# A change to a kernel

A Trainium2 kernel in Tile. Each change is traced through the code before it is run; then its result is given, and at the end why.

## The inputs

From the reference program:

~~~python
D_MODEL = 1024
BATCH = 1
SEQ = 512
DEPTH = 1
MIX_WIDTH = 512
FOX_HEAD_DIM = 64
FOX_HEADS = MIX_WIDTH // FOX_HEAD_DIM
FOX_BLOCK = 128
HGRN_KEY_DIM = 64
HGRN_HEADS = MIX_WIDTH // HGRN_KEY_DIM
HGRN_VAL_DIM = MIX_WIDTH // HGRN_HEADS
HGRN_CHUNK = 64
RWKV_HEAD_DIM = 64
RWKV_HEADS = MIX_WIDTH // RWKV_HEAD_DIM
RWKV_DECAY_RANK = 64
RWKV_ICLR_RANK = 64
RWKV_VRES_RANK = 32
RWKV_GATE_RANK = 128
RWKV_LN_EPS = 64e-5
N_BRANCH = 3
D_FF = 2816
CONV_WIDTH = 3
NORM_EPS = 1e-6
MASK_VALUE = -1e30
LOG_FLOOR = 1e-30
FOX_SIZES = (MIX_WIDTH, MIX_WIDTH, MIX_WIDTH, FOX_HEADS)
HGRN_SIZES = (MIX_WIDTH, MIX_WIDTH, MIX_WIDTH, MIX_WIDTH)
RWKV_SIZES = (MIX_WIDTH, MIX_WIDTH, MIX_WIDTH, RWKV_DECAY_RANK, RWKV_ICLR_RANK, RWKV_GATE_RANK)
GATE_SIZES = (D_MODEL, D_MODEL, D_MODEL)
GROUP_SIZES = (sum(FOX_SIZES), sum(HGRN_SIZES), sum(RWKV_SIZES), sum(GATE_SIZES))
N_IN = sum(GROUP_SIZES)
kernel_name = 'hybrid_fox_hgrn2_rwkv7_block'
_first_inputs = setup_inputs
~~~

The reference program's inputs, by name, type and shape:

~~~text
x: float32 [1, 512, 1024]
c: float32 [1, 1024]
w_ada: float32 [1, 1024, 6144]
b_ada: float32 [1, 6144]
norm1_g: float32 [1, 1024]
norm2_g: float32 [1, 1024]
w_in: float32 [1, 1024, 8456]
fox_b_f: float32 [1, 8]
fox_q_gain: float32 [1, 64]
fox_k_gain: float32 [1, 64]
hgrn_lb: float32 [1, 512]
hgrn_o_gain: float32 [1, 64]
rwkv_mu: float32 [1, 1792]
rwkv_w0: float32 [1, 512]
rwkv_w2: float32 [1, 64, 512]
rwkv_a0: float32 [1, 512]
rwkv_a2: float32 [1, 64, 512]
rwkv_g2: float32 [1, 128, 512]
rwkv_k_k: float32 [1, 512]
rwkv_k_a: float32 [1, 512]
rwkv_r_k: float32 [1, 8, 64]
rwkv_ln_w: float32 [1, 512]
rwkv_ln_b: float32 [1, 512]
rwkv_vres_down: float32 [0, 1024, 32]
rwkv_vres_mu: float32 [0, 32]
rwkv_v0: float32 [0, 512]
rwkv_v2: float32 [0, 32, 512]
w_branch: float32 [1, 3, 512, 1024]
w_out: float32 [1, 1024, 1024]
w_up: float32 [1, 1024, 5632]
conv_w: float32 [1, 3, 5632]
conv_b: float32 [1, 5632]
w_down: float32 [1, 2816, 1024]
~~~

## The kernel

This version passes the check below. Parts that the changes do not touch are left out, as marked.

~~~python
import math
from contextlib import ExitStack
import concourse.bass as bass
import concourse.tile as tile
from concourse import mybir
from concourse._compat import with_exitstack
F32 = mybir.dt.float32
F32R = mybir.dt.float32r
I32 = mybir.dt.int32
AF = mybir.ActivationFunctionType
ALU = mybir.AluOpType
AX = mybir.AxisListType
PSUM = bass.MemoryType.PSUM
DRAM = bass.MemoryType.DRAM
D, S, W, DFF = 1024, 512, 512, 2816
FOX0, HG0, RW0, GA0 = 0, 1544, 3592, 5384
EXPM = math.exp(-0.5)
CONST_COLS = [("ident", 128), ("gmask0", 128), ("gmask1", 128), ("bones", 128),
              ("hind32", 32), ("half16", 2), ("half32", 2), ("id64", 64), ("sel8", 8), ("i16", 256), ("causal", 512)]
CONST_OFF, _o = {}, 0
for _n, _w in CONST_COLS:
    CONST_OFF[_n] = (_o, _o + _w)
    _o += _w
NCONST = _o
LEVELS = (1, 2, 4, 8, 16, 32)
ROWS = [("b_ada", 48), ("norm1_g", 8), ("norm2_g", 8), ("rwkv_mu", 14), ("rwkv_w0", 4), ("rwkv_a0", 4),
        ("rwkv_k_k", 4), ("rwkv_k_a", 4), ("rwkv_r_k", 4), ("rwkv_ln_w", 4), ("rwkv_ln_b", 4),
        ("hgrn_lb", 4), ("fox_q_gain", 1), ("fox_k_gain", 1), ("hgrn_o_gain", 1), ("fox_b_f", 1)]
ROW_OFF, _o = {}, 0
for _n, _w in ROWS:
    ROW_OFF[_n] = _o
    _o += _w
NROWS = _o
NFIRST = 56
@with_exitstack
def block_kernel(ctx: ExitStack, tc: tile.TileContext, I, out, dbg=None, upto=99):
    nc = tc.nc
    sync, v, s, g, pe = nc.sync, nc.vector, nc.scalar, nc.gpsimd, nc.tensor
    P = 128
    cp = ctx.enter_context(tc.tile_pool(name="c", bufs=1))
    hp = ctx.enter_context(tc.tile_pool(name="h", bufs=1))
    wp = ctx.enter_context(tc.tile_pool(name="w", bufs=3))
    bp = ctx.enter_context(tc.tile_pool(name="b", bufs=1))
    dp = ctx.enter_context(tc.tile_pool(name="d", bufs=1, space=DRAM))
    psm = ctx.enter_context(tc.tile_pool(name="psm", bufs=3, space=PSUM))
    psb = ctx.enter_context(tc.tile_pool(name="psb", bufs=5, space=PSUM))
    NP2 = 66
    WB = (3, 6, 6)
    LO_POOL = 3
    ET = mybir.EngineType
    MAN = None
    LAT = (0.7, 2.0)
    MORDER = (1, 0, 2)
    cnt = [0]
    def nm(n):
        cnt[0] += 1
        return f"{n}_{cnt[0]}"
    def T2(n, shape=(P, 512), dt=F32):
        return bp.tile(list(shape), dt, tag="p2", bufs=NP2, name=nm(n))
    def small(n, shape, bufs=2):
        return bp.tile(list(shape), F32, tag="sm_" + n, bufs=bufs, name=nm(n))
    clk = [0.0]
    def mm(o, lhsT, rhs, start=True, stop=True):
        n = rhs.free_size() if hasattr(rhs, "free_size") else math.prod(rhs.shape[1:])
        if rhs.dtype == F32R:
            clk[0] += n / 2400
        else:
            half = (0.5 if lhsT.shape[0] <= 64 else 1.0) * (0.25 if math.prod(lhsT.shape[1:]) <= 32 else 1.0)
            clk[0] += half * max(0.17, n / 600)
        return pe.matmul(o, lhsT=lhsT, rhs=rhs, start=start, stop=stop)
    def transpose(o, i, idn):
        clk[0] += 0.11 if i.shape[0] > 64 else 0.07
        pe.transpose(o, i, idn)
    avail = {}
    def need(*keys):
        for k in keys:
            while k not in avail:
                yield None
        t = max(avail[k][0] for k in keys) - clk[0]
        if t > 0:
            yield t
        return [avail[k][1] for k in keys]
    def post(key, val, lat=0.0):
        avail[key] = (clk[0] + lat, val)
    def run(streams):
        live = [[gen, 0.0, False] for gen in streams]
        while live:
            done = False
            for st in live:
                if st[1] > clk[0] + 1e-9:
                    continue
                c0, n0 = clk[0], len(avail)
                try:
                    lat = next(st[0])
                except StopIteration:
                    live.remove(st)
                    done = True
                    break
                if lat is None and c0 == clk[0] and n0 == len(avail):
                    continue
                lat = lat or 0.0
                st[1] = clk[0] + (lat * LAT[0] + LAT[1] if lat else 0.0)
                done = True
                break
            if not done:
# ... lines 106 to 108 left out
    def PSM():
        return psm.tile([P, 512], F32, tag="mm", name=nm("mm"))
    def PSB():
        return psb.tile([P, 512], F32, tag="br", name=nm("br"))
    def dump(name, ap_sb, ap_dram):
        if dbg is not None and name in dbg:
            sync.dma_start(ap_dram(dbg[name]), ap_sb)
    def bc(ap, axis, shape):
        return ap.unsqueeze(axis).broadcast_to(list(shape))
    def as3(t, b):
        return t.rearrange("p (a b) -> p a b", b=b)
    ET = mybir.EngineType
    if MAN:
        ctx.enter_context(tc.manual_schedule(engines=MAN))
    con = cp.tile([P, NCONST], F32, name="con")
    lmask = cp.tile([P, 6, 64], I32, name="lmask")
    last = {}
    def behind(key, emit):
        if key in last:
            with tc.issue_after(last[key]):
                r = emit()
        else:
            r = emit()
        last[key] = r.ins
        return r
    def first_dma(o, i):
        behind("dma", lambda: sync.dma_start(o, i))
    crow = cp.tile([8, P], F32, name="crow")
    first_dma(crow, I["c"].rearrange("l (a b) -> (l a) b", b=P))
    first_dma(con[:, 0:P], I["consts"][:, 0:P])
    def K(n):
        a, b = CONST_OFF[n]
        return con[:, a:b]
    ident = K("ident")
    neghalf = cp.tile([P, 64], F32, name="neghalf")
    g.memset(neghalf, -0.5)
    ones = cp.tile([P, P], F32, name="ones")
    g.memset(ones, 1.0)
    cols = cp.tile([P, NROWS], F32, name="cols")
    def C(n, j=0, k=1):
        o = ROW_OFF[n] + j
        return cols[:, o:o + k]
    def load_rows(names, first):
        q = first_dma if first else g.dma_start
        rows = T2("rows", [P, P])
        if not first:
            g.memset(rows, 0.0)
        base = 0 if first else NFIRST
        for n, w in names:
            o = ROW_OFF[n] - base
            src = I[n]
            if n == "fox_b_f":
                q(rows[o:o + 1, 0:8], src)
            elif w == 1:
                for hh in range(2):
                    q(rows[o:o + 1, hh * 64:hh * 64 + 64], src)
            else:
                src = src.rearrange("l (a b) -> (l a) b", b=128) if n != "rwkv_r_k" else src.rearrange(
                    "l (a e) d -> (l a) (e d)", e=2)
                q(rows[o:o + w, :], src)
        return rows
    def put_rows(rows, first):
        a, b = (0, NFIRST) if first else (NFIRST, NROWS)
        ps = PSB()
        pe.transpose(ps[:, 0:b - a], rows[0:b - a, :], ident[0:b - a, 0:b - a])
        v.tensor_copy(cols[:, a:b], ps[:, 0:b - a])
    modc = cp.tile([P, 48], F32, name="modc")
    def ada_load(j, start=False):
        raws = []
        for k in range(8):
            raw = T2("ada")
            (first_dma if start else sync.dma_start)(raw, I["w_ada"][0, k * P:(k + 1) * P, j * 512:(j + 1) * 512])
            raws.append(raw)
        return raws
    rows1 = load_rows(ROWS[2:], False)
    ada_raw = {2: ada_load(2, True)}
    rows0 = load_rows(ROWS[:2], True)
    ada_raw[0] = ada_load(0, True)
    xt = [[T2("x") for _ in range(2)] for _ in range(4)]
    for tt in range(4):
        for hf in range(2):
            first_dma(xt[tt][hf], I["x"][0, tt * P:(tt + 1) * P, hf * 512:(hf + 1) * 512])
    ada_raw[3] = ada_load(3, True)
    w_in = I["w_in"][0]
    first_tiles = [RW0 + 12 * P, RW0 + 4 * P, RW0]
    fraw = []
    for c0 in first_tiles:
        raw = wp.tile([P, 4, P], F32, tag="raw", bufs=WB[0], name=nm("raw"))
        first_dma(raw, w_in[0:512, c0:c0 + P].rearrange("(k p) n -> p k n", p=P))
        fraw.append(raw)
    ada_raw[1] = ada_load(1, True)
    for i, c0 in enumerate(first_tiles):
        raw = wp.tile([P, 4, P], F32, tag="raw", bufs=WB[0], name=nm("raw"))
        first_dma(raw, w_in[512:1024, c0:c0 + P].rearrange("(k p) n -> p k n", p=P))
        fraw.append(raw)
    first_dma(con[:, P:], I["consts"][:, P:])
    first_dma(lmask, I["masks"].rearrange("p (a b) -> p a b", b=64))
    ps0 = PSB()
    pe.transpose(ps0[:, 0:8], crow, ident[0:8, 0:8])
    ccol = small("ccol", [P, 8], 1)
    v.tensor_copy(ccol, ps0[:, 0:8])
    cs = small("cs", [P, 8], 1)
    s.activation(cs, ccol, AF.Sigmoid)
    v.tensor_tensor(out=cs, in0=cs, in1=ccol, op=ALU.mult)
    cb = cp.tile([P, 8, 32], F32, name="cb")
    v.tensor_copy(cb, bc(cs, 2, [P, 8, 32]))
    sel = cp.tile([P, 1], F32, name="sel")
    v.tensor_reduce(out=sel, in_=ident.rearrange("p (a b) -> p a b", b=32)[:, :, 0], axis=AX.X, op=ALU.add)
    def ada_put(j, ps):
        v.tensor_tensor(out=modc[:, 4 * j:4 * j + 4], in0=ps[:, 0:4], in1=C("b_ada", 4 * j, 4), op=ALU.add)
    def ada_first(j):
        ps = PSM()
        for k in range(8):
            q = k % 4
            mm(ps[32 * q:32 * q + 32, :], cb[:, k, :], ada_raw[j][k], k < 4, k >= 4)
        part = T2("adap")
        s.activation(part, ps, AF.Copy)
        ps = PSM()
        for q in range(4):
            last["ada"] = mm(ps[:, q:q + 1], part[:, q * P:(q + 1) * P], sel).ins
        ada_put(j, ps)
    def rstd_of(ss, n, eps, dst, w):
        g.tensor_scalar(out=dst, in0=ss, scalar1=1.0 / n, scalar2=eps, op0=ALU.mult, op1=ALU.add)
        g.tensor_tensor(out=dst, in0=dst, in1=neghalf[:, :w], op=ALU.pow)
    hhi = hp.tile([P, 8, 512], F32R, tag="hhi", name="hhi")
    hlo = hp.tile([P, 8, 512], F32R, tag="hlo", name="hlo")
    def normed(xs):
        ss = small("ss", [P, 2], 4)
        for hf in range(2):
            junk = T2("junk")
            last["sq"] = s.activation(junk, xs[hf], AF.Square, accum_out=ss[:, hf:hf + 1]).ins
        v.tensor_tensor(out=ss[:, 0:1], in0=ss[:, 0:1], in1=ss[:, 1:2], op=ALU.add)
        r = small("r", [P, 1], 4)
        rstd_of(ss[:, 0:1], D, 1e-6, r, 1)
        pair = []
        for hf in range(2):
            t = T2("xn")
            last["xn"] = v.tensor_scalar_mul(t, xs[hf], r).ins
            pair.append(t)
        return pair
    def modulation(sc, gname, sc_j, ks):
        v.scalar_tensor_tensor(out=sc[:, ks], in0=modc[:, sc_j + ks.start:sc_j + ks.stop], scalar=1.0,
                               in1=C(gname, ks.start, ks.stop - ks.start), op0=ALU.add, op1=ALU.mult)
    def turned(xn, tts, k):
        ps = PSB()
        for i, tt in enumerate(tts):
            pe.transpose(ps[:, i * P:(i + 1) * P], xn[tt][k // 4][:, (k % 4) * P:(k % 4 + 1) * P], ident)
        return ps
    def modulated(ps, tts, k, sc, sh_j, hi, lo):
        n = len(tts) * P
        tsl = slice(tts[0] * P, tts[0] * P + n)
        hf32 = T2("hf")
        last["mod"] = s.activation(hf32[:, :n], ps[:, :n], AF.Identity, bias=modc[:, sh_j + k:sh_j + k + 1], scale=sc[:, k:k + 1]).ins
        last["hi"] = v.tensor_copy(hi[:, k, tsl], hf32[:, :n]).ins
        v.tensor_tensor(out=lo[:, k, tsl], in0=hf32[:, :n], in1=hi[:, k, tsl].bitcast(F32), op=ALU.subtract)
    nld = [0]
    def split(raw, shape, leng):
        hi = wp.tile(list(shape), F32R, tag="whi", bufs=WB[1], name=nm("whi"))
        lo = wp.tile(list(shape), F32R, tag="wlo", bufs=WB[2], name=nm("wlo"))
        s.activation(hi, raw, AF.Copy)
        (g if leng == "g" else v).tensor_tensor(out=lo, in0=raw, in1=hi.bitcast(F32), op=ALU.subtract)
        return hi, lo
    def load(src, r0, nr, c0, ncol):
        nld[0] += 1
        sh = [P, nr // P, ncol]
        raw = wp.tile(sh, F32, tag="raw", bufs=WB[0], name=nm("raw"))
        sync.dma_start(raw, src[r0:r0 + nr, c0:c0 + ncol].rearrange("(k p) n -> p k n", p=P))
        return split(raw, sh, "g" if nld[0] % LO_POOL == 0 else "v")
    def load4(src, c0, hf):
        hi, lo = load(src, hf * 512, 512, c0, P)
        return [(hi[:, k, :], lo[:, k, :]) for k in range(4)]
    def load8(src, c0):
        return load4(src, c0, 0) + load4(src, c0, 1)
    def mm3(ps, lh, ll, rh, rl, first, last):
        mm(ps, lh, rh, first, False)
        mm(ps, lh, rl, False, False)
        mm(ps, ll, rh, False, last)
    ALLT = list(range(4))
    put_rows(rows0, True)
    ada_first(2)
    ada_first(0)
    xn = [normed(xt[tt]) for tt in range(4)]
    tps = [turned(xn, ALLT, k) for k in range(4)]
    sc1 = small("sc1", [P, 8], 1)
    modulation(sc1, "norm1_g", 8, slice(0, 4))
    for k in range(4):
        modulated(tps[k], ALLT, k, sc1, 0, hhi, hlo)
    fw = []
    for i, raw in enumerate(fraw[:3]):
        with tc.issue_after(last["sq"]), tc.issue_after(last["hi" if i else "xn"]):
            hi, lo = split(raw, [P, 4, P], "v")
        fw.append([(hi[:, k, :], lo[:, k, :]) for k in range(4)])
    fps = []
    ada_first(3)
    tps = [turned(xn, ALLT, k) for k in range(4, 8)]
    ada_first(1)
    modulation(sc1, "norm1_g", 8, slice(4, 8))
    for k in range(4, 8):
        modulated(tps[k - 4], ALLT, k, sc1, 0, hhi, hlo)
    for i in range(3):
        fps.append(PSM())
        for k in range(4):
            mm3(fps[i], fw[i][k][0], fw[i][k][1], hhi[:, k, :], hlo[:, k, :], k == 0, False)
        with tc.issue_after(last["hi"]), tc.issue_after(last["mod"]):
            hi, lo = split(fraw[3 + i], [P, 4, P], "v")
        fw[i] += [(hi[:, k, :], lo[:, k, :]) for k in range(4)]
    with tc.issue_after(last["ada"]):
        put_rows(rows1, False)
    for k in range(8):
        dump("h", hhi[:, k, :].bitcast(F32), lambda d: d[k * P:(k + 1) * P, :])
    HS = [slice(0, 64), slice(64, 128)]
    def chunk_tokens(src, dst):
        ps = PSB()
        for tt in range(4):
            transpose(ps[:, tt * P:(tt + 1) * P], src[:, tt * P:(tt + 1) * P], ident)
        for par in range(2):
            pv = ps[HS[par]].rearrange("p (c e b) -> p c e b", e=2, b=64)
            for hh in range(2):
                for d in dst:
                    s.activation(d(hh, par), pv[:, :, hh, :], AF.Copy)
    def chunk_channels(src):
        ps = PSB()
        for i in range(4):
            transpose(ps[:, i * P:(i + 1) * P], src[:, 2 * i:2 * i + 2, :].rearrange("p a b -> p (a b)"), ident)
        pv = ps.rearrange("p (i e t) -> p i e t", e=2, t=64)
        return [(hh, par, pv[HS[par], :, hh, :]) for hh in range(2) for par in range(2)]
    def by_par(t, hh, par):
        return t[HS[hh]].rearrange("p (i two t) -> p i two t", two=2, t=64)[:, :, par, :]
    def head_rstd(pss, n, eps, dst):
        v.tensor_scalar(out=dst, in0=pss, scalar1=1.0 / n, scalar2=eps, op0=ALU.mult, op1=ALU.add)
        g.tensor_tensor(out=dst, in0=dst, in1=neghalf[:, :dst.shape[-1]], op=ALU.pow)
    def head_spread(rn):
        rnx = T2("rnx")
        v.tensor_copy(as3(rnx, 64), bc(rn, 2, [P, 8, 64]))
        return rnx
    def head_bcast(rnx):
        psr = PSB()
        for tt in range(4):
            transpose(psr[:, tt * P:(tt + 1) * P], rnx[:, tt * P:(tt + 1) * P], ident)
        return psr
    def head_sums(sqs, sums=None):
        n = len(sqs) * P
        ps = PSB()
        for i, sq in enumerate(sqs):
            for q in range(4):
                mm(ps[32 * q:32 * q + 32, i * P:(i + 1) * P], ones[:, 0:32] if sums else K("hind32"), sq[:, q * P:(q + 1) * P])
        t = T2("hs")
        v.tensor_copy(t[:, :n], ps[:, :n])
        yield 0.6
        ps = PSB()
# ... lines 359 to 365 left out
    omlb = small("omlb", [P, 4])
    v.tensor_tensor(out=lbm, in0=C("hgrn_lb", 0, 4), in1=C("hgrn_lb", 0, 4), op=ALU.subtract)
    s.activation(lbe, lbm, AF.Exp)
    v.reciprocal(lbr, lbe)
    v.tensor_tensor(out=lbr, in0=lbr, in1=lbe, op=ALU.mult)
    v.tensor_tensor(out=lb, in0=lbr, in1=lbr, op=ALU.subtract)
    v.tensor_scalar(out=omlb, in0=lb, scalar1=-1.0, scalar2=1.0, op0=ALU.mult, op1=ALU.add)
    def split_y(y):
        hi, lo = T2("yhi", dt=F32R), T2("ylo", dt=F32R)
        s.activation(hi, y, AF.Copy)
        g.tensor_tensor(out=lo, in0=y, in1=hi.bitcast(F32), op=ALU.subtract)
        return hi, lo
    def hgrn(gi):
        sig, q = yield from need(("hf", gi), ("hq", gi))
        gate = T2("gate")
        v.tensor_scalar(out=gate, in0=sig, scalar1=omlb[:, gi:gi + 1], scalar2=lb[:, gi:gi + 1],
# ... lines 382 to 399 left out
        fa = T2("fta")
        for li, m in enumerate(LEVELS):
            ps = PSB()
            for c in range(8):
# ... lines 404 to 417 left out
        V = T2("V", [P, 8, 64])
# ... lines 419 to 423 left out
        ps = PSB()
# ... lines 425 to 433 left out
        ps = PSB()
        for c in range(8):
            for hh in range(2):
                o = ps[HS[hh], c * 64:(c + 1) * 64]
                if c > 0:
                    mm(o, qf[HS[hh], c * 64:(c + 1) * 64], mt[HS[hh], c, :], True, False)
                mm(o, a[HS[hh], c, :], V[HS[hh], c, :], c == 0, True)
        osq = T2("osq")
        s.activation(osq, ps, AF.Square)
# ... lines 443 to 447 left out
        on = T2("on", [P, 8, 64])
# ... lines 449 to 457 left out
    def hgrn_evac(n, gi, ps):
        if n == "hf":
            t = T2("sig")
            s.activation(t, ps, AF.Sigmoid)
        elif n == "hi":
            t = T2("vi")
            s.activation(t, ps, AF.Copy)
        else:
            t, sg = T2(n), T2("sg")
# ... lines 467 to 472 left out
    ncum = dp.tile([2, 8, 512], F32, name="ncum")
# ... lines 474 to 476 left out
    g.memset(wf, 0.0)
    s.dma_start(wf[:, :, 0:8], w_in[:, 1536:1544].rearrange("(k p) n -> p k n", p=P))
    def fox_decay():
        ps = PSB()
        for ip, part in enumerate((hhi, hlo)):
            for k in range(8):
                q = k % 4
                mm(ps[32 * q:32 * q + 32, :], wf[:, k, :], part[:, k, :].bitcast(F32), ip == 0 and k < 4,
                   ip == 1 and k >= 4)
        fp = T2("fp")
        s.activation(fp, ps, AF.Copy)
        yield 1.0
        ps = PSB()
# ... lines 490 to 497 left out
        yield 2.0
        v.scalar_tensor_tensor(out=z, in0=z, scalar=0.0, in1=nz, op0=ALU.min, op1=ALU.subtract)
        one = T2("one", [8, 512])
        g.memset(one, 1.0)
# ... lines 502 to 507 left out
    def fox_evac(n, gi, ps):
        raw = T2(n)
        s.activation(raw, ps, AF.Copy)
        post((n, gi), raw, 1.0)
    def fox(gi):
        rn = small("qkr", [P, 2, 4, 2])
# ... lines 514 to 522 left out
        QK = []
# ... lines 524 to 541 left out
        ps = PSB()
        for tt in range(4):
            transpose(ps[:, tt * P:(tt + 1) * P], vc[:, tt * P:(tt + 1) * P], ident)
        V = T2("fv")
        s.activation(V, ps, AF.Copy)
        yield 1.5
        y = T2("yf")
        for tt in range(4):
            n = (tt + 1) * P
            PTs, Ls = [], []
            for hh in range(2):
                QT, KT = QK[hh], QK[2 + hh]
                ps = PSB()
                mm(ps[:, :n], QT[:, tt * P:(tt + 1) * P], KT[:, :n])
                L = T2("L")
# ... lines 557 to 574 left out
            for hh in range(2):
# ... lines 576 to 578 left out
                PT = T2("PT")
                if hh:
                    s.activation(PT[:, :n], pt[:, :n], AF.Copy)
                else:
                    v.tensor_copy(PT[:, :n], pt[:, :n])
# ... lines 584 to 586 left out
            for st in range(tt + 1):
                for hh in range(2):
                    mm(psy[HS[hh], 0:P], V[:, st * P + hh * 64:st * P + hh * 64 + 64], PTs[hh][:, st * P:(st + 1) * P],
                       st == 0, st == tt)
            s.activation(y[:, tt * P:n], psy[:, 0:P], AF.Copy)
            yield 0.0
        yield 0.5
# ... lines 594 to 596 left out
    for n in ("rwkv_w2", "rwkv_a2"):
        raw, hi, lo = T2("w2", [64, 512]), T2("w2h", dt=F32R), T2("w2l", [64, 512], F32R)
        sync.dma_start(raw, I[n][0])
        for hh in range(2):
            s.activation(hi[HS[hh]], raw, AF.Copy)
# ... lines 602 to 605 left out
    ones64 = cp.tile([P, 64], F32, name="ones64")
# ... lines 607 to 611 left out
    def rwkv_evac(n, j, ps):
        t = T2(n)
        s.activation(t, ps, AF.Identity, scale=omu[:, j:j + 1], bias=0.0)
        v.scalar_tensor_tensor(out=t[:, 1:], in0=ps[:, :511], scalar=C("rwkv_mu", j), in1=t[:, 1:],
                               op0=ALU.mult, op1=ALU.add)
        lat = 1.8
        if n == "rwa":
            s.activation(t[0:64, :], t[0:64, :], AF.Tanh)
            lat = 2.5
        if n == "rg":
            s.activation(t, t, AF.Sigmoid)
            lat = 2.5
        if n == "rwa":
            ll = []
            for hh in range(2):
                st = T2("lst", dt=F32R)
                s.activation(st[0:64], t[HS[hh]], AF.Copy)
                tz = t[0:64]
                if hh:
                    tz = T2("tz", [64, 512])
                    v.tensor_copy(tz, t[64:128])
                v.tensor_tensor(out=st[64:128], in0=tz, in1=st[0:64].bitcast(F32), op=ALU.subtract)
                ll.append(st)
            t, lat = ll, 5.0
        post((n, j % 4 if j < 12 else 0), t, lat)
    def f2(ap):
        return ap.rearrange("p a b -> p (a b)")
    def dview(t, off, dims):
        flat = t if len(t.shape) == 1 else t.rearrange("a b -> (a b)")
        base = flat[0:1]
        return bass.AP(base.tensor, base.offset + off, dims)
    def rwkv_a(gi):
# ... lines 644 to 647 left out
        def lowrank(ps, i):
            mm(ps, w2s[i][0][:, gs], L1[i], True, False)
            mm(ps, w2s[i][1][:, gs], L1[i][0:64, :], False, True)
# ... lines 651 to 658 left out
        sq = T2("ksq")
        s.activation(sq, kx, AF.Square, scale=C("rwkv_k_k", gi))
# ... lines 661 to 689 left out
        AR, BK = [], []
        for hf in range(2):
# ... lines 692 to 702 left out
        rk = T2("rk")
        v.scalar_tensor_tensor(out=rk, in0=rx, scalar=C("rwkv_r_k", gi), in1=kx, op0=ALU.mult, op1=ALU.mult)
        yield 3.0
        G, BT = [[None, None], [None, None]], []
        Ld = T2("Ld", [P, 8, 64])
        for hf in range(2):
            for hh in range(2):
                hs = HS[hh]
                ps = PSB()
                for cl in range(4):
                    mm(ps[:, cl * P:(cl + 1) * P], f2(BK[hf][hs, cl]), f2(AR[hf][hs, cl]))
                G[hh][hf] = T2("G", [P, 4, 128])
                s.activation(Ld[hs, hf * 4:hf * 4 + 4, :], as3(ps, 128)[hs, :, 0:64], AF.Copy)
                v.tensor_tensor(out=G[hh][hf], in0=as3(ps, 128), in1=bc(K(f"gmask{hh}"), 1, [P, 4, P]), op=ALU.mult)
                yield 0.0
        d1 = dp.tile([8 * 8320], F32, tag="d1", bufs=2, name=nm("d1"))
# ... lines 719 to 723 left out
        XZ = T2("XZ", [64, 2, 16, 16])
        X = XZ[:, 0, :, :]
        g.tensor_copy(X.rearrange("p i j -> p (i j)"), K("i16")[0:64, :])
        yield 1.0
        psk = PSB()
        mm(psk, K("bones"), rk)
        bv = T2("bv")
        v.tensor_tensor(out=bv, in0=psk, in1=vx, op=ALU.mult)
        yield 0.0
        for hh in range(2):
# ... lines 734 to 737 left out
            bt = T2("BT", [P, 8, 64])
            s.activation(bt, as3(ps, 64), AF.Copy)
            BT.append(bt)
            yield 0.0
        yield 4.0
        for st in range(15):
            n, w = 15 - st, st + 1
            v.tensor_tensor(out=tmp[:, 0:n, 0:w], in0=bc(lam[:, st, st + 1:], 2, [64, n, w]),
                            in1=bc(X[:, st, 0:w], 1, [64, n, w]), op=ALU.mult)
            v.tensor_tensor(out=X[:, st + 1:, 0:w], in0=X[:, st + 1:, 0:w], in1=tmp[:, 0:n, 0:w], op=ALU.subtract)
            yield 0.5
        g.tensor_copy(XZ[:, 1, :, :], X.rearrange("p i j -> p j i"))
        d2 = dp.tile([2, 8 * 2048], F32, tag="d2", bufs=2, name=nm("d2"))
# ... lines 751 to 754 left out
        UV = [T2("UV", [P, 4, 2, 64]) for _ in range(2)]
        MV = [T2("MV", [P, 4, 2, 64]) for _ in range(2)]
# ... lines 757 to 759 left out
        Q = [slice(32 * q, 32 * q + 32) for q in range(4)]
# ... lines 761 to 765 left out
        ps = PSB()
# ... lines 767 to 769 left out
        Y16 = T2("Y16", [P, 8, 32])
        s.activation(Y16, ps[:, 0:256].rearrange("p (c j) -> p c j", j=32), AF.Copy)
        yield 0.6
        ps = PSB()
# ... lines 774 to 778 left out
        XZ32 = T2("XZ32", [P, 2, 8, 32])
        v.tensor_tensor(out=XZ32, in0=XZ16, in1=ps.rearrange("p (x c j) -> p x c j", x=2, j=32), op=ALU.subtract)
        yield 0.8
        Z64 = T2("Z64", [P, 8, 64])
        v.tensor_tensor(out=Z64.rearrange("p c (b j) -> p c b j", b=2), in0=bc(XZ32[:, 1], 2, [P, 8, 2, 32]),
                        in1=K("half32").unsqueeze(1).unsqueeze(3).broadcast_to([P, 8, 2, 32]), op=ALU.mult)
        ps = PSB()
# ... lines 786 to 789 left out
        for hh in range(2):
            s.activation(Y32[Q[2 * hh + 1]], ps[Q[2 * hh + 1], 0:256].rearrange("p (c j) -> p c j", j=32), AF.Copy)
        yield 0.8
        ps = PSB()
# ... lines 794 to 796 left out
        for hh in range(2):
            v.tensor_scalar(out=Z64[Q[2 * hh], :, 32:64], in0=ps[Q[2 * hh], 0:256].rearrange("p (c j) -> p c j", j=32),
                            scalar1=-1.0, scalar2=0.0, op0=ALU.mult, op1=ALU.add)
            for hf in range(2):
                s.activation(G[hh][hf][HS[hh], :, 0:64], AR[hf][HS[hh], :, 0, :], AF.Copy)
        post(("A", gi), (G, BT, AR, UV, MV, Z64, wc, bv), 1.2)
        yield 0.0
    def rwkv_b(gi):
# ... lines 805 to 808 left out
        for c in range(8):
            hf, cl = c // 4, c % 4
            uv, mv = UV[c % 2][:, c // 2], MV[c % 2][:, c // 2]
            ps = PSB()
            for hh in range(2):
                ho = HS[1 - hh]
                if c > 0:
                    mm(ps[HS[hh], 0:64], G[hh][hf][:, cl, 0:64], mv[:, hh, :])
                else:
                    mm(ps[HS[hh], 0:64], G[hh][hf][ho, cl, 0:64], uv[ho, hh, :])
            xs = xst[:, cl, 0, :]
            v.tensor_copy(xs, ps[:, 0:64])
            if 0 < c < 7:
                for hh in range(2):
# ... lines 823 to 825 left out
            for hh in range(2):
                mm(ps[HS[hh], 64:128], Z64[HS[hh], c, :], xs[HS[hh], :])
            for hh in range(2):
                v.tensor_scalar(out=uv[HS[hh], hh, :], in0=ps[HS[hh], 64:128], scalar1=-1.0, scalar2=0.0,
# ... lines 830 to 843 left out
            for hh in range(2):
                hs = HS[hh]
                o = ps[hs, 192:256]
                if c > 0:
                    mm(o, AR[hf][hs, cl, 1, :], mv[hs, hh, :], True, False)
                mm(o, G[hh][hf][:, cl, 64:128], uv[:, hh, :], c == 0, True)
            s.activation(ot[:, c, :], ps[:, 192:256], AF.Copy)
            yield 0.3
        post(("chained", gi), None)
        sm = small("gsum", [P, 8])
        v.tensor_reduce(out=sm, in_=ot, axis=AX.X, op=ALU.add, negate=True)
        v.tensor_scalar(out=sm, in0=sm, scalar1=1.0 / 64, scalar2=0.0, op0=ALU.mult, op1=ALU.add)
        xc = T2("gxc", [P, 8, 64])
        v.tensor_tensor(out=xc, in0=ot, in1=bc(sm, 2, [P, 8, 64]), op=ALU.add)
        yield 2.0
        sq = T2("gsq", [P, 8, 64])
        s.activation(sq, xc, AF.Square)
        yield 0.7
        vr = small("gvar", [P, 8])
        v.tensor_reduce(out=vr, in_=sq, axis=AX.X, op=ALU.add)
        head_rstd(vr, 64, 64e-5, vr)
        yield 1.5
# ... lines 866 to 881 left out
    mg = []
    def proj(c0, evac, *arg, after=None):
        def compute(w):
            ps = PSM()
            for k in range(8):
                mm3(ps, w[k][0], w[k][1], hhi[:, k, :], hlo[:, k, :], k == 0, k == 7)
                yield 0.0
            evac(*arg, ps)
        return lambda: load8(w_in, c0), compute, after
    def gate_evac(key, ps):
        t = T2("gt")
        s.activation(t, ps, AF.Sigmoid)
        post(key, t)
    def ysplit(i):
        def compute(_):
            for k in range(4):
                y, = yield from need(("y", i, k))
                hi, lo = T2("yhi", dt=F32R), T2("ylo", dt=F32R)
                s.activation(hi, y, AF.Copy)
                (g if k % 2 else v).tensor_tensor(out=lo, in0=y, in1=hi.bitcast(F32), op=ALU.subtract)
                post(("ys", i, k), (hi, lo))
        return lambda: None, compute, [("y", i, k) for k in range(4)]
    mhl, wo = [], []
    wo_raw = []
    def wo_load(k):
        def compute(_):
            for q in range(2):
                wo_raw.append(T2("wo"))
                sync.dma_start(wo_raw[-1], I["w_out"][0, k * P:(k + 1) * P, q * 512:(q + 1) * 512])
            yield 0.0
        return lambda: None, compute, [("gate", MORDER[2], k)]
    def wo_split(k):
        def compute(_):
            for q in range(2):
                raw = wo_raw[2 * k + q]
                hi, lo = T2("wohi", dt=F32R), T2("wolo", dt=F32R)
                s.activation(hi, raw, AF.Copy)
                (g if q else v).tensor_tensor(out=lo, in0=raw, in1=hi.bitcast(F32), op=ALU.subtract)
                wo.append((hi, lo))
            yield 0.0
        return lambda: None, compute, [("gate", MORDER[2], 7)]
    def merge(i, mt, first, final):
        def compute(w):
            whi, wlo = w
            y = []
            for k in range(4):
                y += yield from need(("ys", i, k))
            ps = PSM()
            for k in range(4):
                mm3(ps, whi[:, k, :], wlo[:, k, :], y[k][0], y[k][1], k == 0, k == 3)
                yield 0.0
            gt, = yield from need(("gate", i, mt))
            if first:
                mg.append(T2("mg"))
                v.tensor_tensor(out=mg[mt], in0=ps, in1=gt, op=ALU.mult)
            else:
                v.tensor_tensor(out=gt, in0=ps, in1=gt, op=ALU.mult)
                (v if final else g).tensor_tensor(out=mg[mt], in0=mg[mt], in1=gt, op=ALU.add)
            if final:
                hi, lo = T2("mhi", dt=F32R), T2("mlo", dt=F32R)
                s.activation(hi, mg[mt], AF.Copy)
                v.tensor_tensor(out=lo, in0=mg[mt], in1=hi.bitcast(F32), op=ALU.subtract)
                mhl.append((hi, lo))
        return lambda: load(I["w_branch"][0, i], 0, 512, mt * P, P), compute, [("y", i, k) for k in range(4)] + [("gate", i, mt)]
    def ada_stream():
        yield 60.0
        for j in (6, 7, 8, 9, 4, 5, 10, 11):
            raws = ada_load(j)
            acc = T2("adac")
            yield 3.0
            for k in range(8):
                if k == 0:
                    v.tensor_scalar(out=acc, in0=raws[k], scalar1=cs[:, 0:1], scalar2=0.0, op0=ALU.mult, op1=ALU.add)
                else:
                    v.scalar_tensor_tensor(out=acc, in0=raws[k], scalar=cs[:, k:k + 1], in1=acc, op0=ALU.mult, op1=ALU.add)
                yield 3.0
            if 6 <= j < 10:
                pss = yield from head_sums([acc], "ones32")
                v.tensor_tensor(out=modc[:, 4 * j:4 * j + 4], in0=pss[:, 0, :, 0], in1=C("b_ada", 4 * j, 4), op=ALU.add)
            else:
                bb = T2("bb")
                sync.dma_start(bb, I["b_ada"][0:1, j * 512:(j + 1) * 512].partition_broadcast(P)[:, 0, :])
                ps = PSB()
                mm(ps, ones, acc)
                dst = (gt1 if j < 6 else gt2)[j % 2]
                v.tensor_tensor(out=dst, in0=ps, in1=bb, op=ALU.add)
            yield 3.0
    def big(jobs):
        def pick():
            for i, job in enumerate(jobs):
                if all(k in avail for k in job[2]):
                    del jobs[i]
                    return job, job[0]()
            return None
        nxt = None
        while jobs or nxt:
            if nxt is None:
                nxt = pick()
            if nxt is None:
                yield None
                continue
            cur, nxt = nxt, pick()
            yield from cur[0][1](cur[1])
            yield 0.0
    def proj_rest(i, n, j):
        def compute(_):
            for k in range(4):
                w = fw[i][4 + k]
                mm3(fps[i], w[0], w[1], hhi[:, 4 + k, :], hlo[:, 4 + k, :], False, k == 3)
                yield 0.0
            rwkv_evac(n, j, fps[i])
        return lambda: None, compute, []
    jobs = [proj_rest(0, "rwa", 12), proj_rest(1, "rk", 4), proj_rest(2, "rr", 0)]
    for gi in range(4):
        def gate(n):
            return [(n, gi - 1)] if gi else []
        for n, j in (("rk", 4 + gi), ("rr", gi), ("rv", 8 + gi))[0 if gi else 2:]:
            jobs.append(proj(RW0 + j * P, rwkv_evac, n, j, after=gate("rwkv_a")))
        for n, o in (("hf", 512), ("hq", 0), ("hi", 1024), ("hg", 1536)):
            jobs.append(proj(HG0 + o + gi * P, hgrn_evac, n, gi, after=gate("hgrn")))
        if gi == 0:
            jobs.append(proj(RW0 + 13 * P, rwkv_evac, "rg", 13, after=[]))
        for n, o in (("fq", 0), ("fk", 512), ("fv", 1024)):
            jobs.append(proj(FOX0 + o + gi * P, fox_evac, n, gi, after=gate("fox")))
    first, late = True, [("fox", 3)]
    for i in MORDER:
        jobs.append(ysplit(i))
        for mt in range(8):
            jobs.append(proj(GA0 + i * D + mt * P, gate_evac, ("gate", i, mt), after=late))
            if i == MORDER[2]:
                jobs.append(wo_load(mt))
        late = late + [("y", i, k) for k in range(4)]
        for mt in range(8):
            if i == MORDER[2]:
                jobs.append(wo_split(mt))
            jobs.append(merge(i, mt, first, i == MORDER[2]))
        first = False
    def each(f):
        for gi in range(4):
            post((f.__name__, gi), None)
            yield from f(gi)
    def foxes():
        yield from fox_decay()
        yield from each(fox)
    run([each(rwkv_b), each(rwkv_a), each(hgrn), foxes(), ada_stream(), big(jobs)])
    for k in range(8):
        dump("mg", mg[k], lambda d: d[k * P:(k + 1) * P, :])
    x1 = [mg[2 * tt:2 * tt + 2] for tt in range(4)]
    for tt in range(4):
        for hf in range(2):
            sync.dma_start(x1[tt][hf], I["x"][0, tt * P:(tt + 1) * P, hf * 512:(hf + 1) * 512])
    h2 = [hp.tile([P, 8, 512], F32R, tag=n, name="h2" + n) for n in ("hhi", "hlo")]
    sc2 = small("sc2", [P, 8], 1)
    modulation(sc2, "norm2_g", 32, slice(0, 8))
    xn = [None] * 4
    def out_mm(ps, tt, q, k):
        tsl = slice(tt * P, (tt + 1) * P)
        mm3(ps, mhl[k][0][:, tsl], mhl[k][1][:, tsl], wo[2 * k + q][0], wo[2 * k + q][1], k == 0, k == 7)
    def out_evac(ps, tt, q):
        t = T2("t1")
        v.tensor_tensor(out=t, in0=ps, in1=gt1[q], op=ALU.mult)
        xs = x1[tt][q]
        (v if tt == 3 else g).tensor_tensor(out=xs, in0=xs, in1=t, op=ALU.add)
        if q == 1:
            xn[tt] = normed(x1[tt])
    def norm_half(i):
        tts = [2 * i, 2 * i + 1]
        for k in range(8):
            ps = turned(xn, tts, k)
            hf32 = T2("hf")
            tsl = slice(i * 256, i * 256 + 256)
            s.activation(hf32[:, 0:256], ps[:, 0:256], AF.Identity, bias=modc[:, 24 + k:25 + k], scale=sc2[:, k:k + 1])
            v.tensor_copy(h2[0][:, k, tsl], hf32[:, 0:256])
            (g if k % 2 else v).tensor_tensor(out=h2[1][:, k, tsl], in0=hf32[:, 0:256], in1=h2[0][:, k, tsl].bitcast(F32),
                                              op=ALU.subtract)
    tiles = [(tt, q) for tt in range(4) for q in range(2)]
    pss = [PSM() for _ in range(3)]
    for k in range(8):
        for ps, (tt, q) in zip(pss, tiles):
            out_mm(ps, tt, q, k)
    for ps, (tt, q) in zip(pss, tiles):
        out_evac(ps, tt, q)
    for i, (tt, q) in enumerate(tiles[3:]):
        ps = PSM()
        for k in range(8):
            out_mm(ps, tt, q, k)
# ... lines 1068 to 1070 left out
    for tt in range(4):
# ... lines 1072 to 1076 left out
    cw = cp.tile([P, 4, 44], F32, name="cw")
    ps = PSB()
# ... lines 1079 to 1082 left out
    def up_mm(w, ps, tsl):
        for k in range(8):
            mm3(ps[:, tsl], w[k][0], w[k][1], h2[0][:, k, tsl], h2[1][:, k, tsl], k == 0, k == 7)
    begun = []
    for jj in (0, 22, 1):
        begun.append((load8(w_up, jj * P), PSM()))
        up_mm(*begun[-1], slice(0, 256))
    norm_half(1)
    for b in begun:
        up_mm(*b, slice(256, 512))
    ACT = []
    for j in range(22):
        us = []
        for part in range(2):
# ... lines 1097 to 1099 left out
            else:
                w = load8(w_up, jj * P)
                ps = PSM()
                up_mm(w, ps, slice(0, 512))
            u = T2("u")
# ... lines 1105 to 1112 left out
        ahi, alo = T2("ahi", dt=F32R), T2("alo", dt=F32R)
        s.activation(ahi, us[0], AF.Copy)
        v.tensor_tensor(out=alo, in0=us[0], in1=ahi.bitcast(F32), op=ALU.subtract)
        ACT.append((ahi, alo))
    acc = [PSM() for _ in range(3)] + [PSB() for _ in range(5)]
    w_down = I["w_down"][0]
    KT = 19
    def down_mm(k, q, tt, w):
        tsl = slice(tt * P, (tt + 1) * P)
        mm3(acc[tt * 2 + q], ACT[k][0][:, tsl], ACT[k][1][:, tsl], w[0][:, 0, :], w[1][:, 0, :], k == 0, k == 21)
    for k in range(KT):
        for q in range(2):
# ... lines 1125 to 1129 left out
        for tt in range(4):
# ... lines 1131 to 1158 left out
    for mm in LEVELS:
        masks.append((s_ // (2 * mm) == t_ // (2 * mm)) & (t_ % (2 * mm) >= mm) & (s_ % (2 * mm) < mm))
    return np.ascontiguousarray(con), np.ascontiguousarray(np.concatenate(masks, axis=1).astype(np.int32))
_INS = ['x', 'c', 'w_ada', 'b_ada', 'norm1_g', 'norm2_g', 'w_in', 'fox_b_f', 'fox_q_gain', 'fox_k_gain',
# ... lines 1163 to 1165 left out
def kernel(**inputs):
    import numpy as _np
    import concourse.bacc as _bacc
    import concourse.tile as _tile
    from concourse import mybir as _mybir
    from concourse.bass_utils import run_bass_kernel_spmd as _run
    nc = _bacc.Bacc("TRN2", target_bir_lowering=False, num_devices=1)
    arrays, aps = {}, {}
    feeds = {n: _np.ascontiguousarray(inputs[n]) for n in _INS}
    feeds["consts"], feeds["masks"] = _constants(_np)
    for name, a in feeds.items():
        arrays[f"in_{name}_dram"] = a
        aps[name] = nc.dram_tensor(f"in_{name}_dram", a.shape, _mybir.dt.from_np(a.dtype), kind="ExternalInput").ap()
    out = nc.dram_tensor("out_0_dram", (1, S, D), F32, kind="ExternalOutput").ap()
    with _tile.TileContext(nc) as tc:
        block_kernel(tc, aps, out)
    r = _run(nc, [arrays], core_ids=[0])
    return r.results[0]["out_0_dram"]
~~~

## The check

Each version is built for the chip and then run in the instruction-level simulator with its race detector on. The run must end, and the outputs must be finite and agree with the reference within bounds. A version can fail by a data race, a semaphore race, a deadlock, NaN or inf, wrong values, a read of memory that it has not written, or a refusal by the build. The simulator fills memory that was never written with NaN and refuses most reads of bytes that still belong to an earlier tile. Tile gives a tile its slot at its first write; tiles of one tag take their slots in the order in which the code first writes them, while other ready work may be reordered; a deadlock over slots is found when the kernel is built.

## Change 1, to the kernel above

~~~diff
--- before.py
+++ after.py
@@ -46,6 +46,8 @@
     psb = ctx.enter_context(tc.tile_pool(name="psb", bufs=5, space=PSUM))
     NP2 = 66
     WB = (3, 6, 6)
+    NF = 3
+    FIRST = [RW0 + 12 * P, RW0 + 4 * P, RW0, RW0 + 8 * P]
     LO_POOL = 3
     ET = mybir.EngineType
     MAN = None
@@ -183,24 +185,22 @@
     rows1 = load_rows(ROWS[2:], False)
     ada_raw = {2: ada_load(2, True)}
     rows0 = load_rows(ROWS[:2], True)
-    ada_raw[0] = ada_load(0, True)
     xt = [[T2("x") for _ in range(2)] for _ in range(4)]
     for tt in range(4):
         for hf in range(2):
             first_dma(xt[tt][hf], I["x"][0, tt * P:(tt + 1) * P, hf * 512:(hf + 1) * 512])
-    ada_raw[3] = ada_load(3, True)
+    ada_raw[0] = ada_load(0, True)
     w_in = I["w_in"][0]
-    first_tiles = [RW0 + 12 * P, RW0 + 4 * P, RW0]
+    first_tiles = FIRST[:NF]
     fraw = []
-    for c0 in first_tiles:
-        raw = wp.tile([P, 4, P], F32, tag="raw", bufs=WB[0], name=nm("raw"))
-        first_dma(raw, w_in[0:512, c0:c0 + P].rearrange("(k p) n -> p k n", p=P))
-        fraw.append(raw)
-    ada_raw[1] = ada_load(1, True)
-    for i, c0 in enumerate(first_tiles):
-        raw = wp.tile([P, 4, P], F32, tag="raw", bufs=WB[0], name=nm("raw"))
-        first_dma(raw, w_in[512:1024, c0:c0 + P].rearrange("(k p) n -> p k n", p=P))
-        fraw.append(raw)
+    for hf in range(2):
+        for c0 in first_tiles:
+            raw = T2("fraw", [P, 4, P])
+            first_dma(raw, w_in[hf * 512:hf * 512 + 512, c0:c0 + P].rearrange("(k p) n -> p k n", p=P))
+            fraw.append(raw)
+        if hf == 0:
+            ada_raw[3] = ada_load(3, True)
+            ada_raw[1] = ada_load(1, True)
     first_dma(con[:, P:], I["consts"][:, P:])
     first_dma(lmask, I["masks"].rearrange("p (a b) -> p a b", b=64))
     ps0 = PSB()
@@ -232,7 +232,7 @@
         g.tensor_tensor(out=dst, in0=dst, in1=neghalf[:, :w], op=ALU.pow)
     hhi = hp.tile([P, 8, 512], F32R, tag="hhi", name="hhi")
     hlo = hp.tile([P, 8, 512], F32R, tag="hlo", name="hlo")
-    def normed(xs):
+    def norm_stats(xs):
         ss = small("ss", [P, 2], 4)
         for hf in range(2):
             junk = T2("junk")
@@ -240,12 +240,16 @@
         v.tensor_tensor(out=ss[:, 0:1], in0=ss[:, 0:1], in1=ss[:, 1:2], op=ALU.add)
         r = small("r", [P, 1], 4)
         rstd_of(ss[:, 0:1], D, 1e-6, r, 1)
+        return r
+    def norm_scale(xs, r):
         pair = []
         for hf in range(2):
             t = T2("xn")
             last["xn"] = v.tensor_scalar_mul(t, xs[hf], r).ins
             pair.append(t)
         return pair
+    def normed(xs):
+        return norm_scale(xs, norm_stats(xs))
     def modulation(sc, gname, sc_j, ks):
         v.scalar_tensor_tensor(out=sc[:, ks], in0=modc[:, sc_j + ks.start:sc_j + ks.stop], scalar=1.0,
                                in1=C(gname, ks.start, ks.stop - ks.start), op0=ALU.add, op1=ALU.mult)
@@ -286,32 +290,42 @@
     ALLT = list(range(4))
     put_rows(rows0, True)
     ada_first(2)
-    ada_first(0)
-    xn = [normed(xt[tt]) for tt in range(4)]
-    tps = [turned(xn, ALLT, k) for k in range(4)]
     sc1 = small("sc1", [P, 8], 1)
     modulation(sc1, "norm1_g", 8, slice(0, 4))
+    xn, rs = [], [norm_stats(xt[0])]
+    for tt in range(4):
+        if tt < 3:
+            rs.append(norm_stats(xt[tt + 1]))
+        xn.append(norm_scale(xt[tt], rs[tt]))
+    tps = [turned(xn, ALLT, k) for k in range(4)]
+    ada_first(0)
+    def fsplit(i):
+        hi, lo = T2("fwh", [P, 4, P], F32R), T2("fwl", [P, 4, P], F32R)
+        s.activation(hi, fraw[i], AF.Copy)
+        (g if i % 2 else v).tensor_tensor(out=lo, in0=fraw[i], in1=hi.bitcast(F32), op=ALU.subtract)
+        return [(hi[:, k, :], lo[:, k, :]) for k in range(4)]
+    def fmm(i, k):
+        mm3(fps[i], fw[i][k][0], fw[i][k][1], hhi[:, k, :], hlo[:, k, :], k == 0, k == 7)
+    fw = [fsplit(i) for i in range(NF)]
+    fps = [PSM() for i in range(3)] + [PSB() for i in range(3, NF)]
     for k in range(4):
         modulated(tps[k], ALLT, k, sc1, 0, hhi, hlo)
-    fw = []
-    for i, raw in enumerate(fraw[:3]):
-        with tc.issue_after(last["sq"]), tc.issue_after(last["hi" if i else "xn"]):
-            hi, lo = split(raw, [P, 4, P], "v")
-        fw.append([(hi[:, k, :], lo[:, k, :]) for k in range(4)])
-    fps = []
+        for i in range(2):
+            fmm(i, k)
+    for i in range(2, 3):
+        for k in range(4):
+            fmm(i, k)
     ada_first(3)
     tps = [turned(xn, ALLT, k) for k in range(4, 8)]
+    for i in range(3, NF):
+        for k in range(4):
+            fmm(i, k)
     ada_first(1)
     modulation(sc1, "norm1_g", 8, slice(4, 8))
     for k in range(4, 8):
         modulated(tps[k - 4], ALLT, k, sc1, 0, hhi, hlo)
-    for i in range(3):
-        fps.append(PSM())
-        for k in range(4):
-            mm3(fps[i], fw[i][k][0], fw[i][k][1], hhi[:, k, :], hlo[:, k, :], k == 0, False)
-        with tc.issue_after(last["hi"]), tc.issue_after(last["mod"]):
-            hi, lo = split(fraw[3 + i], [P, 4, P], "v")
-        fw[i] += [(hi[:, k, :], lo[:, k, :]) for k in range(4)]
+    for i in range(NF):
+        fw[i] += fsplit(NF + i)
     with tc.issue_after(last["ada"]):
         put_rows(rows1, False)
     for k in range(8):
@@ -985,17 +999,16 @@
             yield 0.0
     def proj_rest(i, n, j):
         def compute(_):
-            for k in range(4):
-                w = fw[i][4 + k]
-                mm3(fps[i], w[0], w[1], hhi[:, 4 + k, :], hlo[:, 4 + k, :], False, k == 3)
+            for k in range(4, 8):
+                fmm(i, k)
                 yield 0.0
             rwkv_evac(n, j, fps[i])
         return lambda: None, compute, []
-    jobs = [proj_rest(0, "rwa", 12), proj_rest(1, "rk", 4), proj_rest(2, "rr", 0)]
+    jobs = [proj_rest(i, n, j) for i, (n, j) in enumerate((("rwa", 12), ("rk", 4), ("rr", 0), ("rv", 8))[:NF])]
     for gi in range(4):
         def gate(n):
             return [(n, gi - 1)] if gi else []
-        for n, j in (("rk", 4 + gi), ("rr", gi), ("rv", 8 + gi))[0 if gi else 2:]:
+        for n, j in (("rk", 4 + gi), ("rr", gi), ("rv", 8 + gi))[0 if gi else NF - 1:]:
             jobs.append(proj(RW0 + j * P, rwkv_evac, n, j, after=gate("rwkv_a")))
         for n, o in (("hf", 512), ("hq", 0), ("hi", 1024), ("hg", 1536)):
             jobs.append(proj(HG0 + o + gi * P, hgrn_evac, n, gi, after=gate("hgrn")))
~~~

### Trace

1. The diff, hunk by hunk.
 - `NF = 3` and `FIRST` with four column offsets. These are constants only.
 - Load order: `ada_raw[0]` moves behind the x loads. The six `fraw` tiles move from `wp` tag "raw" (3 slots) to tag "p2" (66 slots). `ada_raw[3]` and `ada_raw[1]` load between the two halves.
 - `normed` is split into `norm_stats` and `norm_scale`.
 - Prologue: `modulation` of k 0..3 comes before the norms, and `ada_first(0)` comes after the first `turned`. `fsplit` writes p2 tiles. `fps` (three `PSM()` tiles) is filled for k 0..3 before `ada_first(3)` and `ada_first(1)`.
 - `proj_rest` calls `fmm(i, k)` for k 4..7. The job lists are indexed by `NF`.

2. Shapes and dtypes. `T2("fraw", [P, 4, P])` holds 4·128 = 512 fp32 = 2048 bytes per partition, the size of the largest other p2 tiles. `fsplit` writes F32R of the same size, and F32R tiles already sit in this tag (`T2("yhi", dt=F32R)`). The source `w_in[hf * 512:hf * 512 + 512, c0:c0 + P]` rearranges to [128, 4, 128]. With hf 0 appended first, `fraw[0..2]` are rows 0..511 and `fraw[3..5]` rows 512..1023. `fsplit(NF + i)` therefore picks the second half of the same column tile, and `fw[i][4..7]` match `hhi[:, 4..7]`. The indexing holds.

3. Engine legality. `s.activation(hi, fraw[i], AF.Copy)` and the subtraction on `g` or `v` have only SBUF operands. The Trainium skill's PSUM page bars GpSimd from PSUM, and no PSUM operand appears on `g` here. This is legal.

4. Do the p2 slots suffice? First writes in code order: rows1 1, ada2 8 (9), rows0 1 (10), x 8 (18), ada0 8 (26), fraw 3 (29), ada3 8 (37), ada1 8 (45), fraw 3 (48). Then `adap` of `ada_first(2)` makes 49, eight junk 57, eight xn 65, `adap` of `ada_first(0)` 66. The next six, `fwh`/`fwl`, need releases. By then the eight ada2 tiles have had their last uses in `ada_first(2)`, rows0 in `put_rows`, and junk and x in the norms; none of these waits for a later tile. Tag p2 causes no cycle in the prologue.

5. Are the modulation inputs written before they are read? `modulation(sc1, "norm1_g", 8, slice(0, 4))` reads `modc[:, 8:12]`, written by `ada_put(2, ps)` in the preceding `ada_first(2)`. `C("norm1_g", 0, 4)` comes from `cols` 48..51, inside the first 56 columns of `put_rows(rows0, True)`. `modulated(..., sh_j = 0)` reads `modc[:, 0:4]`, written by `ada_first(0)`, which the new order still places before it. Nothing unwritten is read.

6. Norm helpers. Iteration tt = 0 has `rs` of length 2 and uses `rs[0]`; tt = 2 appends `rs[3]`; tt = 3 uses `rs[3]`. Four `ss` and four `r` tiles are made, and each tag has 4 buffers. `xn` ends with four pairs, as `turned` expects.

7. Tag "br" (psb, 5 slots). `put_rows` and `ps0` are copied out at once. `tps` for k 0..3 takes four tiles, each released by its `modulated` activation, which needs `ada_first(0)` only. The second four `tps` are first written after those reads in code order. `range(3, NF)` is empty, so no `fps` tile is in psb. No cycle is seen in this tag.

8. Tag "mm" (psm, `bufs=3`). The first writes in the new code order are:
 - `ada_first(2)`: tiles 1 and 2, the sums and then the `sel` products. Tile 1 is released by `s.activation(part, ps, AF.Copy)`, tile 2 by `ada_put`.
 - `ada_first(0)`: tiles 3 and 4, released likewise.
 - `fps[0]` and `fps[1]`: tiles 5 and 6, first written by `fmm(0, 0)` and `fmm(1, 0)` in the k loop. `fps[2]`: tile 7, first written by `fmm(2, 0)`.
 - `ada_first(3)`: `ps = PSM()`, tile 8, first written by its first `mm(ps[32 * q:32 * q + 32, :], ...)`.
 Tile 8 needs one of three slots. Tiles 1 to 4 can be gone, so the question is whether 5, 6 or 7 can be released before it.

9. What releases `fps[i]`? Its only reader is `rwkv_evac(n, j, fps[i])`, called in `proj_rest` after `for k in range(4, 8): fmm(i, k)`. Those matmuls also access the tile, so the release depends on them. `fmm(i, 4)` reads `hhi[:, 4, :]` and `hlo[:, 4, :]`. They are written by `modulated(tps[0], ALLT, 4, sc1, 0, hhi, hlo)`, which takes `scale=sc[:, 4:5]` and `bias=modc[:, 4:5]`.

10. Where do those come from? `sc1[:, 4:8]` is written by `modulation(sc1, "norm1_g", 8, slice(4, 8))` from `modc[:, 12:16]`, which `ada_put(3, ps)` writes at the end of `ada_first(3)`. The bias `modc[:, 4:8]` comes from `ada_first(1)`. Both begin with a `PSM()` tile. So tile 8 waits for a release of 5, 6 or 7; each release waits for `fmm(i, 4..7)`; those wait for `hhi[:, 4..7]`; and these wait for `ada_first(3)`, whose first matmul waits for tile 8. The cycle is closed.

11. Could a different schedule escape it? Tiles of one tag take their first writes in code order, so tile 8 cannot be placed ahead of `fps[0..2]`. Nor can an eighth tile share a slot while all three are unread. The old code escaped because `fps.append(PSM())` stood after both `ada_first(3)` and `ada_first(1)`; the diff removes that order while `psm` stays at three buffers and `ada_first` still calls `PSM()`.

12. Accumulation flags. `fmm` starts at k == 0 and stops at k == 7, each group in its own bank, so no `first_mm` from another group would clear its bits. The arithmetic of the split groups is unchanged.

13. Jobs. With `NF = 3` the zip gives the same three `proj_rest` jobs, and `[0 if gi else NF - 1:]` starts at index 2, as before. Nothing is lost there.

14. Weighing. Shapes, engines, p2 and psb slots, reads before writes and job indices close on the printed lines. The one fault is the slot cycle in tag "mm": three unfinished `fps` accumulators hold all three slots while `ada_first(3)`, which their remaining matmuls depend on, needs another. It holds on every order and rests on no omitted line. The forecast is a deadlock over slots, found when the kernel is built.

Verdict before the run: it deadlocks (chance of passing: 2 in 100).

### Result

The version deadlocked.

~~~text
DeadlockException: Deadlock detected!
Tile whi_191_742 (needed by I-744, InstActivation from kernel.py::272) is waiting for a slot of tag 'whi' of pool 'w' (bufs=6); all of that tag's slots are held by whi_153_588, whi_156_594, whi_160_617, whi_163_623, whi_180_687, whi_183_693.
Tile raw_207_803 (needed by I-804, InstDMACopy from kernel.py::279) is waiting for a slot of tag 'raw' of pool 'w' (bufs=3); all of that tag's slots are held by raw_190_740, raw_193_746, raw_204_797.
Tile mm_101_393 (needed by I-394, InstMatmult from kernel.py::72) is waiting for a slot of tag 'mm' of pool 'psm' (bufs=3); all of that tag's slots are held by mm_94_338, mm_95_339, mm_96_340.
If the tiles on a line above must be live at the same time, raise bufs= for their tag or give some of them another tag.
  line 1193, in kernel: with _tile.TileContext(nc) as tc:
~~~

## Trying a fix

Steps 8 to 10 found this. `mm_101_393` is the tile 8 of step 8; its holders `mm_94_338`, `mm_95_339` and `mm_96_340` are `fps[0..2]`. The `whi_191_742` and `raw_207_803` lines likely follow downstream. `ada_first` needs a slot outside "mm": "br" keeps one spare.

~~~diff
--- before.py
+++ after.py
@@ -218,5 +218,5 @@
         v.tensor_tensor(out=modc[:, 4 * j:4 * j + 4], in0=ps[:, 0:4], in1=C("b_ada", 4 * j, 4), op=ALU.add)
     def ada_first(j):
-        ps = PSM()
+        ps = PSB()
         for k in range(8):
             q = k % 4
@@ -224,5 +224,5 @@
         part = T2("adap")
         s.activation(part, ps, AF.Copy)
-        ps = PSM()
+        ps = PSB()
         for q in range(4):
             last["ada"] = mm(ps[:, q:q + 1], part[:, q * P:(q + 1) * P], sel).ins
~~~

`fps[0..2]` are now the only prologue tiles in "mm". In "br" the four `tps` of each half wait for `ada_first(0)` or `ada_first(1)`, whose two tiles pass one after the other through the fifth slot, so five suffice. Eight banks stay in use. The p2 count of step 4 continues to 88 writes with enough tiles releasable. The remaining risk is p2 pressure in the streams, partly on omitted lines, and looks small. Chance of passing: 88 in 100.

The patched version passed the check.

The run confirms that with both `ada_first` tiles in "br" no slot cycle is left and the outputs pass; the patched version was not run on a chip. For the check the patch cures the fault, and the early `fmm` calls of the change stay. It gives up slack: the two tiles of `ada_first(0)`, and likewise those of `ada_first(1)`, must pass one after the other through the one "br" slot that four waiting `tps` leave free. Creating `fps` after `ada_first(1)` would also break the cycle, but lose the early matmuls.

## Why change 1 failed

The statement of the check supplies the rule: a tile takes its slot at its first write, and tiles of one tag are first written in code order. An accumulator keeps its slot until its last reader, so no tile that its remaining matmuls depend on may queue behind it for that slot. Before the change, both late `ada_first` calls had their turn in the tag before any accumulator opened.

On a chip. The build stops while the instructions are being ordered, so no program exists and nothing reaches a chip.

The trace in hindsight. The trace forecast the deadlock rightly, and steps 8 to 10 decided it. Step 7 has one false phrase, "which needs `ada_first(0) only`". The activation also takes `scale=sc[:, k:k + 1]`, which `modulation` forms from `modc[:, 8:12]`, written by `ada_first(2)`; step 5 had said as much. The slip changes nothing, since both calls precede it. The p2 count of 66 before the six `fwh`/`fwl` tiles recounts correctly, and the message names no p2 or "br" tile. The trace did not foresee the 'whi' and 'raw' lines. They are likely consequences, since the patched version passed with `WB` unchanged.

To carry over. When accumulators are opened earlier in the code, list every tile of their tag that is first written before they can be read out, and check whether finishing them depends on one of those tiles. If it does, that tile is first written behind them, and they hold all of the tag's slots, the build deadlocks.
